# A change to a kernel

A Trainium2 kernel in raw Bass. Each change is traced through the code before it is run; then its result is given, and at the end why.

## The inputs

From the reference program:

~~~python
D_MODEL = 1024
BATCH = 1
SEQ = 512
DEPTH = 1
DEC_BATCH = 8
DEC_SEQ = 8
PAST_LEN = 256
PAGE_SIZE = 128
N_HEADS = 8
N_KV = 2
GROUP = N_HEADS // N_KV
HEAD_DIM = 64
ATTN_W = N_HEADS * HEAD_DIM
KV_W = N_KV * HEAD_DIM
CMP_LEN = 32
CMP_STRIDE = 16
SEL_LEN = 64
N_SEL = 8
WINDOW = 512
Q_BLOCK = 128
FORCE_BONUS = 1000.0
CONV_CH = D_MODEL // 2
CONV_WIDTH = 31
D_FF = 2816
FFN_CONV_WIDTH = 3
IN_W = ATTN_W + 6 * KV_W + 3 * N_HEADS + 2 * CONV_CH + 2 * D_MODEL
EPS = 1e-6
NEG = -1e30
TINY = 1e-30
kernel_name = "nsa_conformer_gated_hybrid_step"
~~~

The reference program's inputs, by name, type and shape:

~~~text
x_prompt: float32 [1, 512, 1024]
x_sample: float32 [8, 8, 1024]
cache_kv: float32 [1, 20, 128, 4, 2, 64]
state_kv_win: float32 [1, 8, 256, 2, 2, 64]
state_conv: float32 [1, 8, 30, 512]
state_ffn: float32 [1, 8, 2, 5632]
page_table: int32 [8, 2]
norm_mix_pre: float32 [1, 1024]
norm_mix_post: float32 [1, 1024]
norm_ffn_pre: float32 [1, 1024]
norm_ffn_post: float32 [1, 1024]
w_in: float32 [1, 1024, 4376]
w_phi_k: float32 [1, 2048, 64]
b_phi_k: float32 [1, 64]
w_phi_v: float32 [1, 2048, 64]
b_phi_v: float32 [1, 64]
w_attn_out: float32 [1, 512, 1024]
conv_w: float32 [1, 31, 512]
conv_b: float32 [1, 512]
conv_ln_g: float32 [1, 512]
conv_ln_b: float32 [1, 512]
w_conv_out: float32 [1, 512, 1024]
w_out: float32 [1, 1024, 1024]
w_up: float32 [1, 1024, 5632]
ffn_conv_w: float32 [1, 3, 5632]
ffn_conv_b: float32 [1, 5632]
w_down: float32 [1, 2816, 1024]
~~~

## The kernel

This version passes the check below. Parts that the changes do not touch are left out, as marked.

~~~python
from contextlib import ExitStack
import concourse.bass as bass
from concourse import mybir
F32 = mybir.dt.float32
F32R = mybir.dt.float32r
BF16 = mybir.dt.bfloat16
I32 = mybir.dt.int32
ALU = mybir.AluOpType
ACT = mybir.ActivationFunctionType
AX = mybir.AxisListType
P = 128
D = 1024
KT = D // P
SEQ = 512
DB, DT = 8, 8
NS = DB * DT
NT = SEQ + NS
TT = 5
HALF = NT // 2
PAST = 256
PAGE = 128
NPG = DB * PAST // PAGE
HEADS, KVH, G, HD = 8, 2, 4, 64
CL, CS = 32, 16
NCP = (SEQ - CL) // CS + 1
NCS = (PAST + DT - CL) // CS + 1
CC_T = SEQ + DB * PAST
NCALL = (CC_T - CL) // CS + 1
CH = 512
CT = CH // P
CW = 31
HIST = CW - 1
SB_S = HIST + DT
EXT = HIST + SEQ + DB * SB_S
FF = 2816
FT = FF // P
FW = 3
UEXT = 2 + SEQ + DB * (2 + DT)
CEXT = UEXT - 2
EPS = 1e-6
NEG = -1e30
TINY = 1e-30
OFF_KV = 512
OFF_GATE = OFF_KV + 6 * 128
OFF_GLU = OFF_GATE + 24
OFF_MRG = OFF_GLU + 2 * CH
IN_W = OFF_MRG + 2 * D
ROWS = [P] * 4 + [NS]
P_FW = 0
P_CW = P_FW + FW * 2 * FT
P_FB = P_CW + CW * CT
P_CB = P_FB + 2 * FT
P_GPRE = P_CB + CT
P_GFFN = P_GPRE + KT
P_LNG = P_GFFN + KT
P_LNB = P_LNG + CT
P_ALL = P_LNB + CT
S_GLU = 0
S_KV = S_GLU + 2 * CT
S_Q = S_KV + 6
S_GATE = S_Q + 4
S_G1 = S_GATE + 1
S_MRG = S_G1 + KT
S_OUT = S_MRG + 2 * KT
S_UP = S_OUT + KT
S_DOWN = S_UP + 2 * FT
S_END = S_DOWN + FT
MRG_DMAS = [1, 3]
KV_SLOT = (2, 3, 0, 4, 1, 5)
S_CMP_K = S_KV + 1
S_CST = S_KV + 4
S_TOK = S_Q
LN_MEAN, LN_XC, LN_SQ, LN_VAR, LN_TAKE = (49, 55), (50, 56), (51, 57), (61, 63), (62, 64)
SEQ_GROUPS = [(0, 3), (3, 3), (6, 2)]
AHEAD = 1
def slot_dmas(s):
    if S_Q <= s < S_GATE:
        return 2
    if S_MRG <= s < S_OUT:
        return MRG_DMAS[(s - S_MRG) % 2]
    if s == S_OUT + 1:
        return MRG_DMAS[1]
    return 1
def raw_value(s):
    return 16 * sum(slot_dmas(x) for x in range(s % 2, s + 1, 2))
UNITS = [(i, r, g, c) for i in (3, 2, 1, 0) for r in range(G) for c in (1, 2) for g in range(KVH)]
UNITS += [(4 + hf, 0, g, c) for hf in range(2) for c in (0, 1, 2) for g in range(KVH)]
NU = len(UNITS)
NPAIR = NU // 2
LAST = [max(n for n, u in enumerate(UNITS) if u[0] == q) for q in range(6)]
LN_ROOT, LN_NORM, LN_SWISH = NU, NU, NU + 4
FIRST = [min(n for n, u in enumerate(UNITS) if u[0] == q) for q in range(6)]
def place(q):
    return 3 - q if q < 4 else q
def width(n):
    q, _, _, c = UNITS[n]
    return (q + 1) * P if q < 4 else (DB * NCS if c == 0 else PAST + NS)
def build_layer(nc, x_prompt, x_sample, cache_kv, state_kv_win, state_conv, state_ffn, page_table,
# ... lines 99 to 104 left out
    with ctx:
        base = (nc.sbuf_base + 63) // 32 * 32
        def at(name, shape, dt, col):
            return nc.alloc_sbuf_tensor_at(name, shape, dt, offset=base + 4 * col)
        A = 0
        B = A + 2 * KT * NT
        C = B + 6 * 1024
        DD = C + 4 * NT
        E = DD + 6 * NT
        FV = E + TT * 768
        GK = FV + NPG * P
        H = GK + 2 * DB * PAST
        I = H + NPG * P
        J = I + 4096 + 2 * CC_T + 2 * 768
        K = J + CT * EXT + CT * NT + 8
# ... lines 120 to 132 left out
        gT = at("gT", [24, NT], F32, DD + 2 * NT)
# ... lines 134 to 136 left out
        phi = at("phi", [P, CL, P], F32, I)
        cc = at("cc", [P, 2, CS, CC_T // CS], F32, I + 4096)
        page = at("page", [P, 2, 768], F32, I + 4096 + 2 * CC_T)
        cst = at("cst", [P, 3, CH], F32, I + 4096 + 2 * CC_T)
# ... lines 141 to 152 left out
        ext = at("ext", [P, CT, EXT], F32, J)
        YC = J + CT * EXT + 8
# ... lines 155 to 186 left out
        def small(name, shape, dt=F32):
            cols = 1
            for d in shape[1:]:
                cols *= d
            if dt == BF16:
                cols = (cols + 1) // 2
            t = at(name, shape, dt, used[0])
            used[0] += (cols + 7) // 8 * 8
            return t
        ident = small("ident", [P, P])
# ... lines 197 to 230 left out
        ps = ctx.enter_context(nc.psum_tensor("ps", [P, 8, 512], F32))
        pf = ps[:, :, :].rearrange("p b n -> p (b n)")
        LO = 512 - HALF
        def pair(q, a=0, b=NT, m=P):
            return pf[0:m, 1024 * q + LO + a:1024 * q + LO + b]
        def sem(name):
            return ctx.enter_context(nc.semaphore(name))
# ... lines 238 to 240 left out
        slot_used = sem("slot_used")
# ... lines 242 to 245 left out
        bphi_in = sem("bphi_in")
        page_in = [sem("page_in0"), sem("page_in1")]
        phi_in = sem("phi_in")
        pool_init = sem("pool_init")
        const_ok = sem("const_ok")
        par_t = sem("par_t")
        par_ok = sem("par_ok")
# ... lines 253 to 267 left out
        past_ev = sem("past_ev")
# ... lines 269 to 280 left out
        gt_ok = sem("gt_ok")
# ... lines 282 to 284 left out
        ktok_t = sem("ktok_t")
        ktok_ok = sem("ktok_ok")
        cst_t = sem("cst_t")
        cst_ok = sem("cst_ok")
        cst_out = sem("cst_out")
        kv_out = sem("kv_out")
        win_out = sem("win_out")
        cmp_mm = sem("cmp_mm")
        cmp_ok = sem("cmp_ok")
# ... lines 294 to 395 left out
        def zps(i):
            q = 1024 * (i % 3)
            return pf[:, q:q + KT * ROWS[i]].rearrange("p (k t) -> p k t", t=ROWS[i])
        def mrg_step(b):
            return sum(MRG_DMAS[j % 2] for j in range(4) if (S_MRG + j) % 2 == b)
        def mrg_raw(j):
            return raw_value(S_MRG + j)
        def tap(c, l, part):
            w = par[:, P_CW + l * CT + c:P_CW + l * CT + c + 1]
            if part == 0:
                return w, ext[:, c, l:l + SEQ], yc[:, c, 0:SEQ]
            return (w, ext[:, c, HIST + SEQ:EXT].rearrange("p (b t) -> p b t", t=SB_S)[:, :, l:l + DT],
                    yc[:, c, SEQ:NT].rearrange("p (b t) -> p b t", t=DT))
        block = ctx.enter_context(nc.Block())
        @block.sync
        def _(sp):
            for i in range(4):
                sp.dma_start(x[:, i, :], x_prompt[0, i * P:(i + 1) * P, :]).then_inc(x_in[i], 16)
            sp.dma_start(x[0:NS, 4, :], xs_v).then_inc(x_in[4], 16)
            def ring_free(s):
                sp.wait_ge(hi_done, s - 1)
                sp.wait_ge(lo_done, s - 1)
            def col_tile(s, v, c0, n=P):
                if s >= 2:
                    ring_free(s)
                dst = rawk[:, s % 2] if n == P else raw[:, s % 2, 0:KT * n].rearrange("p (k n) -> p k n", n=n)
                sp.dma_start(dst, v[:, :, c0:c0 + n]).then_inc(raw_in[s % 2], 16)
            for c in range(CT):
                col_tile(S_GLU + 2 * c, w_in_v, OFF_GLU + CH + c * P)
# ... lines 425 to 432 left out
                    sp.dma_start(rawk[:, s % 2, :, g * HD:(g + 1) * HD], w_in_v[:, :, c0:c0 + HD])\
                      .then_inc(raw_in[s % 2], 16)
            col_tile(S_GATE, w_in_v, OFF_GATE, 24)
            for m in range(KT):
                col_tile(S_G1 + m, w_in_v, OFF_MRG + D + m * P)
            with sp.Fori(0, KT // 2) as i:
                for j in range(4):
                    b = (S_MRG + j) % 2
                    c1 = sp.snap((2 * i + j // 2 + 1) * P + (OFF_MRG if j % 2 == 0 else 0))
                    split = sp.snap(4 * i + (S_MRG + j - 1))
                    sp.wait_ge(lo_done, split)
                    if j % 2 == 0:
                        sp.dma_start(rawk[:, b], w_in_v[:, :, bass.ds(c1 - P, P)]).then_inc(raw_in[b], 16)
                    else:
                        for g in range(KVH):
                            sp.dma_start(rawk[g * HD:(g + 1) * HD, b, 0:G], w_ao_v[g, :, :, bass.ds(c1 - P, P)])\
                              .then_inc(raw_in[b], 16)
                        sp.dma_start(rawk[:, b, G:KT], w_co_v[:, :, bass.ds(c1 - P, P)]).then_inc(raw_in[b], 16)
            for half in range(2):
                for kc in range(KT // 2):
# ... lines 453 to 460 left out
            with sp.Fori(0, FT) as i:
                for j in range(2):
                    b = (S_UP + j) % 2
                    c1 = sp.snap((i + 1) * P + j * FF)
                    split = sp.snap(2 * i + (S_UP + j - 1))
                    sp.wait_ge(lo_done, split)
                    sp.dma_start(rawk[:, b], w_up_v[:, :, bass.ds(c1 - P, P)]).then_inc(raw_in[b], 16)
            for half in range(2):
                for kc in range(FT // 2):
# ... lines 470 to 473 left out
            for i in range(TT):
                sp.wait_ge(y_ok, i + 1)
                dst = y_prompt[0, i * P:(i + 1) * P, :] if i < 4 else ys_v
                sp.dma_start(dst, x1[0:ROWS[i], i, :]).then_inc(y_out, 16)
            sp.wait_ge(y_out, 16 * TT)
        @block.gpsimd
        def _(pool):
# ... lines 481 to 484 left out
            def fill(t, v):
                pool.wait_ge(pool_init, init[0])
                nc.gpsimd.memset(t, v).then_inc(pool_init, 1)
                init[0] += 1
            def select(t, op, fillv, b0, pattern, cm):
                pool.wait_ge(pool_init, init[0])
                nc.gpsimd.affine_select(out=t, in_=t, compare_op=op, fill=fillv, base=b0, pattern=pattern,
                                        channel_multiplier=cm).then_inc(pool_init, 1)
                init[0] += 1
            fill(ident[:, :], 0.0)
            select(ident[:, :], ALU.not_equal, 1.0, 0, [[-1, P]], 1)
            pool.wait_ge(pool_init, init[0])
            nc.gpsimd.tensor_copy(identb[:, :], ident[:, :]).then_inc(const_ok, 1)
            pool.wait_ge(ptab_in, 16)
            def load_page(n):
                if n >= 2:
                    pool.wait_ge(past_t, n - 1)
                    pool.wait_ge(vcopy, 2 * (n - 1))
                pg = pool.value_load(ptab[0:1, n:n + 1], min_val=0, max_val=cache_kv.shape[1] - 1)
                pool.dma_start(page[:, n % 2, 0:512], cache_v[bass.ds(pg, 1)].rearrange("a t n -> (a t) n"))\
                    .then_inc(page_in[n % 2], 16)
                pool.dma_start(page[:, n % 2, 512:768], swin_v[n]).then_inc(page_in[n % 2], 16)
            load_page(0)
            load_page(1)
# ... lines 509 to 532 left out
            nc.gpsimd.memset(mean_w[:, :], 1.0 / CH).then_inc(const_ok, 1)
            def load_phi(w):
                for g in range(KVH):
                    pool.dma_start(phi[g * HD:(g + 1) * HD, :, g * HD:(g + 1) * HD],
                                   w[0].rearrange("(l h) e -> h l e", h=HD)).then_inc(phi_in, 16)
            load_phi(w_phi_k)
            for g in range(KVH):
                for q, b in enumerate((b_phi_k, b_phi_v)):
                    pool.dma_start(bphi[g * HD:(g + 1) * HD, q:q + 1], b[0].unsqueeze(1)).then_inc(bphi_in, 16)
            for n in range(NPG):
                pool.wait_ge(page_in[n % 2], 32 * (n // 2 + 1))
                nc.gpsimd.tensor_copy(vsel[:, n, :], page[:, n % 2, 384:512]).then_inc(vcopy, 1)
                nc.gpsimd.tensor_copy(vwin[:, n, :], page[:, n % 2, 640:768]).then_inc(vcopy, 1)
                if n + 2 < NPG:
                    load_page(n + 2)
# ... lines 548 to 550 left out
                pool.wait_ge(kv_ok, j + 1)
                nc.gpsimd.tensor_copy(cc[:, j, :, 0:SEQ // CS],
                                      kvT[:, KV_SLOT[j], 0:SEQ].rearrange("p (a s) -> p s a", s=CS)).then_inc(cc_ok, 1)
            pool.wait_ge(cmp_mm, 1)
            load_phi(w_phi_v)
            for l in range(1, CW):
                pool.wait_ge(conv_prod, 2 * (l + 1))
                if l > 1:
# ... lines 559 to 574 left out
            for i in range(TT):
                src = x_prompt[0, i * P:(i + 1) * P, :] if i < 4 else xs_v
                pool.dma_start(x1[0:ROWS[i], i, :], src).then_inc(x1_in, 16)
            pool.wait_ge(slot_used, S_OUT)
            pool.wait_ge(kv_out, 16 * (4 * 2 + 1 + DB))
            pool.dma_start(sf[:, :], state_ffn[0].rearrange("b t f -> (b t) f")).then_inc(sf_in, 16)
# ... lines 581 to 598 left out
            pool.wait_ge(kv_out, 16 * (4 * 2 + 1 + DB))
            pool.wait_ge(cst_out, 16 * (1 + DB))
            pool.wait_ge(ffn_out, 32)
        @block.scalar
        def _(act):
# ... lines 604 to 615 left out
            def hi(s):
                act.wait_ge(raw_in[s % 2], raw_value(s))
                if s >= 2:
                    act.wait_ge(slot_used, s - 1)
                n = KT * 24 if s == S_GATE else 1024
                nc.scalar.copy(wh[:, s % 2, 0:n], raw[:, s % 2, 0:n]).then_inc(hi_done, 1)
            def z_high(i):
                m = ROWS[i]
                act.wait_ge(z_full, i + 1)
                nc.scalar.copy(zh[:, :, i * P:i * P + m], zps(i)).then_inc(zhi_ok, 1)
            act.wait_ge(rs_step, 1)
            nc.scalar.activation(ss[:, 0:1], ss[:, 0:1], ACT.Sqrt).then_inc(root_on, 1)
# ... lines 628 to 651 left out
            def cmp_bias(j):
                dst = (kcmp, vcmpT)[j]
                act.wait_ge(cmp_mm, j + 1)
                bk = 4
                nc.scalar.activation(dst[:, 0:NCP], ps[:, bk, 0:NCP], ACT.Identity, bias=bphi[:, j:j + 1])\
                    .then_inc(cmp_ok, 1)
                nc.scalar.activation(
                    dst[:, NCP:].rearrange("p (b n) -> p b n", n=NCS),
                    ps[:, bk, SEQ // CS:SEQ // CS + DB * PAST // CS].rearrange("p (b n) -> p b n", b=DB)[:, :, 0:NCS],
                    ACT.Identity, bias=bphi[:, j:j + 1]).then_inc(cmp_ok, 1)
            def state_rows_out():
                act.wait_ge(vcopy, 2 * NPG)
                act.wait_ge(cst_t, 1)
                nc.scalar.copy(cst[96:96 + HIST, 2, :], ps[0:HIST, 5, :]).then_inc(cst_ok, 1)
                for q, (_, nb) in enumerate(SEQ_GROUPS):
                    act.wait_ge(cst_t, q + 2)
                    nc.scalar.copy(cst[0:nb * SB_S, q, :], ps[0:nb * SB_S, (6, 7, 4)[q], :]).then_inc(cst_ok, 1)
                act.wait_ge(cst_ok, 4)
                act.dma_start(conv_prompt[0, 0], cst[96:96 + HIST, 2, :]).then_inc(cst_out, 16)
                for b in range(DB):
                    r0 = (b % 3) * SB_S + DT
                    act.dma_start(conv_sample[0, b], cst[r0:r0 + HIST, b // 3, :]).then_inc(cst_out, 16)
            def kv_rows(i):
                act.wait_ge(ktok_t, i + 1)
                b0 = (6 if i < 4 else 4) * 512
                nc.scalar.copy(ktok[0:ROWS[i], i, :], pf[0:ROWS[i], b0:b0 + 768]).then_inc(ktok_ok, 1)
            def kv_rows_out(i):
                act.wait_ge(ktok_ok, i + 1)
                act.dma_start(kvp_v[i * P:(i + 1) * P, :], ktok[:, i, 0:512]).then_inc(kv_out, 16)
                act.dma_start(winp_v[i * P:(i + 1) * P, :], ktok[:, i, 512:768]).then_inc(kv_out, 16)
            def conv_products(l0, l1):
                for l in range(l0, l1):
                    if l == 0:
                        act.wait_ge(hist_ok, 2 * CT)
                        act.wait_ge(glu_p, CT)
                        act.wait_ge(glu_ok, CT)
                    if l >= 4:
                        act.wait_ge(conv_3, l - 3)
                    for part in range(2):
                        w, src, dst = tap(CT - 1, l, part)
                        if l == 0:
                            nc.scalar.activation(dst, src, ACT.Identity, bias=par[:, P_CB + CT - 1:P_CB + CT],
                                                 scale=w).then_inc(conv_prod, 1)
                            continue
                        prod = cprod[:, l % 3, 0:SEQ] if part == 0 \
                            else cprod[:, l % 3, SEQ:NT].rearrange("p (b t) -> p b t", t=DT)
                        nc.scalar.activation(prod, src, ACT.Copy, scale=w).then_inc(conv_prod, 1)
            def cmp_exp(i):
                act.wait_ge(ce_in, i + 1)
                if i >= 1:
                    act.wait_ge(pc_ok, i)
                nc.scalar.activation(se[:, :, :], sc[:, :, :], ACT.Exp).then_inc(ce_ok, 1)
            for s in range(S_MRG):
                act.wait_ge(slot_used, s + 1)
                if s < S_MRG - 1:
                    hi(s + 2)
                e = s
                if s < S_KV:
                    if s % 2 == 0:
                        act.wait_ge(glu_p, s // 2)
                        act.wait_ge(glu_ok, s // 2)
                        nc.scalar.activation(sg[:, :], pair(e % 2), ACT.Sigmoid).then_inc(sg_ok, 1)
                elif s < S_Q:
                    nc.scalar.copy(kvT[:, KV_SLOT[s - S_KV], :], pair(e % 2)).then_inc(kv_ok, 1)
                elif s < S_GATE:
                    nc.scalar.mul(qT[:, s - S_Q, :], pair(e % 2), HD ** -0.5).then_inc(q_ok, 1)
                elif s == S_GATE:
                    nc.scalar.activation(gT[:, :], pair(e % 2, m=24), ACT.Sigmoid).then_inc(gt_ok, 1)
                else:
                    nc.scalar.activation(g1[:, s - S_G1, :], pair(e % 2), ACT.Sigmoid).then_inc(g1_ok, 1)
                if s == S_Q + 2:
                    cmp_bias(1)
                if s == S_CMP_K + 1:
                    act.wait_ge(bphi_in, 64)
                    cmp_bias(0)
                if S_CMP_K < s < S_MRG:
                    n = S_MRG - 1 - S_CMP_K
                    conv_products(CW * (s - S_CMP_K - 1) // n, CW * (s - S_CMP_K) // n)
                if s == S_CST:
                    state_rows_out()
                if s >= S_TOK and s < S_GATE:
                    kv_rows(s - S_TOK)
                    if s > S_TOK:
                        kv_rows_out(s - S_TOK - 1)
                if s == S_GATE - 1:
                    kv_rows(TT - 1)
                    kv_rows_out(TT - 2)
            act.wait_ge(q_ok, G)
            nc.scalar.copy(qs[:, :, :].rearrange("p h (b r t) -> p (h b) r t", r=G, t=DT),
                           qT[:, :, SEQ:NT].rearrange("p r (b t) -> p b r t", t=DT)).then_inc(qs_ok, 1)
            act.wait_ge(mid_t, 1)
            nc.scalar.copy(gtok[:, 0:4, :], ps[:, 5, 0:96].rearrange("p (i c) -> p i c", c=24)).then_inc(gtok_ok, 1)
            nc.scalar.copy(gtok[0:NS, 4, :], ps[0:NS, 5, 96:120]).then_inc(gtok_ok, 1)
            act.wait_ge(cst_out, 16 * (1 + DB))
            cmp_exp(0)
            act.wait_ge(conv_3, CW - 1)
            for n in range(NU + 7):
# ... lines 749 to 755 left out
                if 0 <= m < NU and m % 2:
# ... lines 757 to 760 left out
                    if q < 4:
                        nc.scalar.copy(pT_at[m % 4][:, 0:width(m)], ps[:, 4 + m % 2, 0:width(m)]).then_inc(pt_odd, 1)
                    elif c == 0:
                        nc.scalar.copy(pT_at[m % 4][0:DB * NCS, 0:P], ps[0:DB * NCS, 4 + m % 2, 0:P])\
                            .then_inc(pt_odd, 1)
                    else:
                        nc.scalar.copy(pT_at[m % 4][:, 0:PAST], ps[:, 4 + m % 2, 0:PAST]).then_inc(pt_half, 1)
                        nc.scalar.copy(pT_at[m % 4][0:NS, PAST:PAST + P], ps[0:NS, 4 + m % 2, PAST:PAST + P])\
                            .then_inc(pt_odd, 1)
                if n == 2:
                    act.wait_ge(vc_t, 1)
                    nc.scalar.copy(vcp[:, :], ps[0:NCP, 6, 256:256 + P]).then_inc(vc_ok, 1)
                    nc.scalar.copy(vcs[:, :], ps[0:DB * NCS, 6, 384:384 + P]).then_inc(vc_ok, 1)
                if n == 4:
                    hi(S_MRG + 1)
                if n == 5:
                    act.wait_ge(ktok_ok, TT)
                    act.dma_start(kvs_v, ktok[0:NS, TT - 1, 0:512]).then_inc(kv_out, 16)
                if 6 <= n < 6 + DB:
# ... lines 780 to 823 left out
            def square(i, half, s_end, junk_i, done):
                if half == 1 and i < TT - 1:
                    act.wait_ge(o_tile if s_end == S_UP else d_tile, i + 1)
                else:
                    act.wait_ge(slot_used, s_end)
                m = ROWS[i]
                nc.scalar.activation(junk_i[0:m], ps[0:m, (half * TT + i) % 8, :], ACT.Square,
                                     accum_out=ssh[0:m, half, i:i + 1]).then_inc(done, 1)
# ... lines 832 to 874 left out
            for kc in range(FT // 2):
                hi(S_DOWN + kc + 2)
                for q in range(2 * kc, min(2 * kc + 2, 11)):
                    act.wait_ge(ul_t, q + 1)
                    nc.scalar.copy(ustage[:, q * 512:(q + 1) * 512], ps[0:18, 5 + q % 3, :]).then_inc(ul_ev, 1)
            act.wait_ge(ffn_out, 32)
            act.wait_ge(gp2_in, 16)
            def root4(i):
                act.wait_ge(rs4_step, 2 * i + 2)
                m = ROWS[i]
                nc.scalar.activation(rstd[0:m, i:i + 1], ss[0:m, i:i + 1], ACT.Sqrt).then_inc(rs4, 1)
# ... lines 886 to 897 left out
        def _(dve):
            def lo(s):
                dve.wait_ge(hi_done, s + 1)
                n = KT * 24 if s == S_GATE else 1024
                nc.vector.tensor_tensor(wl[:, s % 2, 0:n], raw[:, s % 2, 0:n], wh[:, s % 2, 0:n].bitcast(F32),
                                        ALU.subtract).then_inc(lo_done, 1)
# ... lines 904 to 906 left out
            nc.vector.memset(ss[:, :], 0.0).then_inc(rs_step, 1)
            nc.vector.memset(ext[:, :, 0:HIST], 0.0).then_inc(ext0, 1)
            def z_low(i):
                m = ROWS[i]
                dve.wait_ge(zhi_ok, i + 1)
                nc.vector.tensor_tensor(zl[:, :, i * P:i * P + m], zps(i), zh[:, :, i * P:i * P + m].bitcast(F32),
                                        ALU.subtract).then_inc(z_ok, 1)
# ... lines 914 to 938 left out
            for hf in range(2):
                dve.wait_ge(scv_t, hf + 1)
                for c in range(CT):
                    b0 = HIST + SEQ + 4 * hf * SB_S
                    nc.vector.tensor_copy(
                        ext[:, c, b0:b0 + 4 * SB_S].rearrange("p (b t) -> p b t", t=SB_S)[:, :, 0:HIST],
                        ps[:, 4 + hf, c * 120:(c + 1) * 120].rearrange("p (b t) -> p b t", t=HIST)).then_inc(hist_ok, 1)
            def past(n):
                dve.wait_ge(past_t, n + 1)
                bk = 4 + n % 4
                a0 = (SEQ + n * P) // CS
                for j in range(2):
                    nc.vector.tensor_copy(cc[:, j, :, a0:a0 + P // CS],
                                          ps[:, bk, j * P:(j + 1) * P].rearrange("p (a s) -> p s a", s=CS))\
                        .then_inc(past_ev, 1)
                nc.vector.tensor_copy(kpast[:, :, n * P:(n + 1) * P],
                                      ps[:, bk, 256:512].rearrange("p (j t) -> p j t", j=2)).then_inc(past_ev, 1)
            def conv_taps(done, tiles, l0, l1):
                for l in range(l0, l1):
                    for part in range(2):
                        for n, c in enumerate(tiles):
                            w, src, dst = tap(c, l, part)
                            if l == 0:
                                if part == 0 and n == 0:
                                    dve.wait_ge(hist_ok, 2 * CT)
                                    dve.wait_ge(ext0, 1)
                                    dve.wait_ge(glu_p, tiles[-1] + 1)
                                    dve.wait_ge(glu_ok, tiles[-1] + 1)
                                nc.vector.tensor_scalar(dst, src, w, par[:, P_CB + c:P_CB + c + 1], ALU.mult,
                                                        ALU.add).then_inc(done, 1)
                            else:
                                dve.wait_ge(done, (2 * (l - 1) + part) * len(tiles) + n + 1)
                                nc.vector.scalar_tensor_tensor(dst, src, w, dst, ALU.mult, ALU.add)\
                                    .then_inc(done, 1)
            cstep = [0]
            def link(ins):
                cstep[0] += 1
                ins.then_inc(cs_step, 1)
                dve.wait_ge(cs_step, cstep[0])
            def cmp_soft(i):
                dve.wait_ge(cs_full, i + 1)
                link(nc.vector.tensor_tensor(
                    sc[:, :, :], ps[:, 7, 0:HEADS * 32].rearrange("p (h n) -> p h n", n=32)[:, :, 0:NCP],
                    cneg[:, 3 - i, :].unsqueeze(1).broadcast_to([P, HEADS, NCP]), ALU.add))
                link(nc.vector.tensor_reduce(cmax[:, :], sc[:, :, :], AX.X, ALU.max))
                nc.vector.tensor_tensor(sc[:, :, :], sc[:, :, :],
                                        cmax[:, :].unsqueeze(2).broadcast_to([P, HEADS, NCP]),
                                        ALU.subtract).then_inc(ce_in, 1)
# ... lines 987 to 999 left out
            def cmp_turn(i, hf):
                dve.wait_ge(pct_full, 2 * i + hf + 1)
                if i >= 2:
                    dve.wait_ge(pv_done, LAST[3 - (i - 2)] + 1)
                nc.vector.tensor_copy(pcT[:, i % 2, 4 * hf:4 * hf + 4, :].rearrange("p h t -> p (h t)"),
                                      ps[0:NCP, 7, :]).then_inc(pct_ok, 1)
            for s in range(S_MRG):
                if s < S_MRG - 1:
                    lo(s + 2)
                e = s
                if s < S_KV:
                    past(2 * s)
                    past(2 * s + 1)
                    if s % 2:
                        c = s // 2
                        dve.wait_ge(sg_ok, c + 1)
                        dve.wait_ge(slot_used, s + 1)
                        nc.vector.tensor_tensor(ext[:, c, HIST:HIST + SEQ], sg[:, 0:SEQ], pair(e % 2, 0, SEQ),
                                                ALU.mult).then_inc(glu_p, 1)
# ... lines 1019 to 1024 left out
                    s0 = S_GLU + 2 * (tiles[-1] + 1)
                    if s0 <= s < S_MRG:
                        conv_taps(done, tiles, CW * (s - s0) // (S_MRG - s0), CW * (s + 1 - s0) // (S_MRG - s0))
                if s == S_GATE:
                    dve.wait_ge(cst_out, 16 * (1 + DB))
                    cmp_soft(0)
            dve.wait_ge(gtok_ok, 2)
# ... lines 1032 to 1145 left out
            def gained(i, half, sq, out, gain, done):
                dve.wait_ge(sq, half * TT + i + 1)
                m = ROWS[i]
                cols = slice(half * 512, (half + 1) * 512)
                nc.vector.tensor_tensor(out[0:m, i, cols], ps[0:m, (half * TT + i) % 8, :], gain[0:m, cols],
                                        ALU.mult).then_inc(done, 1)
            def first_half(sq, pre):
                dve.wait_ge(sq, TT)
                nc.vector.tensor_scalar(ssh[:, 0, 0:4], ssh[:, 0, 0:4], 1.0 / D, EPS, ALU.mult, ALU.add)\
                    .then_inc(pre, 1)
                nc.vector.tensor_scalar(ssh[0:NS, 0, 4:5], ssh[0:NS, 0, 4:5], 1.0 / D, EPS, ALU.mult, ALU.add)\
                    .then_inc(pre, 1)
            def mean_square(i, sq, pre, step):
                m = ROWS[i]
                dve.wait_ge(sq, TT + i + 1)
                dve.wait_ge(pre, 2)
                nc.vector.scalar_tensor_tensor(ss[0:m, i:i + 1], ssh[0:m, 1, i:i + 1], 1.0 / D, ssh[0:m, 0, i:i + 1],
                                               ALU.mult, ALU.add).then_inc(step, 1)
                dve.wait_ge(step, 2 * i + 1)
                nc.vector.reciprocal(ss[0:m, i:i + 1], ss[0:m, i:i + 1]).then_inc(step, 1)
            def add_normed(i, src, rs, ev, ok):
                m = ROWS[i]
                dve.wait_ge(rs, i + 1)
                dve.wait_ge(ev, TT + i + 1)
                nc.vector.scalar_tensor_tensor(x1[0:m, i, :], src[0:m, i, :], rstd[0:m, i:i + 1], x1[0:m, i, :],
                                               ALU.mult, ALU.add).then_inc(ok, 1)
# ... lines 1172 to 1258 left out
        def _(pe):
            def three(out, a, b, start, stop):
                (ah, al), (bh, bl) = a, b
                nc.tensor.matmul(out, ah, bh, start=start, stop=False)
                nc.tensor.matmul(out, ah, bl, start=False, stop=False)
                return nc.tensor.matmul(out, al, bh, start=False, stop=stop)
            def tile(q, slot, k0, kn, src, m=P, view=None, halves=(0, 1)):
                for h in halves:
                    cols = slice(h * HALF, (h + 1) * HALF)
                    for k in range(kn):
                        if view is None:
                            w = (whk[:, slot, k0 + k, :], wlk[:, slot, k0 + k, :])
                        else:
                            w = (view[0][:, k, :], view[1][:, k, :])
                        last = three(pair(q, h * HALF, (h + 1) * HALF, m), w,
                                     (src[0][:, k, cols], src[1][:, k, cols]), k == 0, k == kn - 1)
                return last
# ... lines 1276 to 1281 left out
            def turn_x(src, full, taken):
                for k in range(KT):
                    if k >= 4:
                        pe.wait_ge(taken, k - 3)
                    for i in range(TT):
                        c0 = 1024 * (k % 4) + i * P
                        mm = nc.tensor.transpose(pf[:, c0:c0 + ROWS[i]], src[0:ROWS[i], i, k * P:(k + 1) * P],
                                                 ident[0:ROWS[i], 0:ROWS[i]])
                    mm.then_inc(full, 1)
                pe.wait_ge(taken, KT)
# ... lines 1292 to 1302 left out
            m = P_ALL - 2 * P
            nc.tensor.transpose(ps[:, 6, 2 * P:P_ALL], par_raw[0:m, 2, :], ident[0:m, 0:m]).then_inc(par_t, 1)
            pe.wait_ge(z_ok, 3)
            pe.wait_ge(scv_in, 32)
# ... lines 1307 to 1311 left out
            def past(n):
                pe.wait_ge(page_in[n % 2], 32 * (n // 2 + 1))
                if n == 0:
                    pe.wait_ge(hist_ok, 2 * CT)
                    pe.wait_ge(par_ok, 2)
                if n >= 4:
                    pe.wait_ge(past_ev, 3 * (n - 3))
                for j, c0 in enumerate((0, 128, 256, 512)):
                    mm = nc.tensor.transpose(ps[:, 4 + n % 4, j * P:(j + 1) * P], page[:, n % 2, c0:c0 + P],
                                             ident[:, :])
                mm.then_inc(past_t, 1)
            def compress(j, t0=0, t1=CL):
                if t0 == 0:
                    pe.wait_ge(phi_in, 32 * (j + 1))
                    pe.wait_ge(cc_ok, j + 1)
                    pe.wait_ge(past_ev, 3 * NPG)
                    if j == 1:
                        pe.wait_ge(cst_ok, 4)
                for t in range(t0, t1):
                    mm = nc.tensor.matmul(ps[:, 4, 0:NCALL], phi[:, t, :],
                                          cc[:, j, t % CS, t // CS:t // CS + NCALL],
                                          start=(t == 0), stop=(t == CL - 1))
                if t1 == CL:
                    mm.then_inc(cmp_mm, 1)
            def state_rows():
                for c in range(CT):
                    mm = nc.tensor.transpose(ps[0:HIST, 5, c * P:(c + 1) * P], ext[:, c, SEQ:SEQ + HIST], ident[:, :])
                mm.then_inc(cst_t, 1)
                for q, (b0, nb) in enumerate(SEQ_GROUPS):
                    if q == 2:
                        pe.wait_ge(cmp_ok, 2)
                    for c in range(CT):
                        c0 = HIST + SEQ + b0 * SB_S
                        mm = nc.tensor.transpose(ps[0:nb * SB_S, (6, 7, 4)[q], c * P:(c + 1) * P],
                                                 ext[:, c, c0:c0 + nb * SB_S], ident[:, :])
                    mm.then_inc(cst_t, 1)
            def kv_rows(i):
                if i == 0:
                    pe.wait_ge(kv_ok, 6)
                    pe.wait_ge(cst_ok, 4)
                elif i < 4:
                    pe.wait_ge(ktok_ok, i)
                else:
                    pe.wait_ge(cmp_ok, 4)
                for j in range(6):
                    c0 = (6 if i < 4 else 4) * 512 + j * P
                    mm = nc.tensor.transpose(pf[0:ROWS[i], c0:c0 + P], kvT[:, KV_SLOT[j], i * P:i * P + ROWS[i]], ident[:, :])
                mm.then_inc(ktok_t, 1)
            def cmp_scores(i):
                q0 = (3 - i) * P
                if i == 0:
                    pe.wait_ge(q_ok, G)
                    pe.wait_ge(ktok_ok, TT - 1)
                else:
                    pe.wait_ge(pct_ok, 2 * i)
                for h in range(HEADS):
                    g, r = h // G, h % G
                    if h == G:
                        pe.wait_ge(cs_half, i + 1)
                    mm = nc.tensor.matmul(ps[:, 7, h * 32:h * 32 + NCP], qT[g * HD:(g + 1) * HD, r, q0:q0 + P],
                                          kcmp[g * HD:(g + 1) * HD, 0:NCP], start=True, stop=True)
                    if h == G - 1:
                        mm.then_inc(cs_half, 1)
                mm.then_inc(cs_full, 1)
            z = (zh, zl)
            for s in range(S_MRG):
                pe.wait_ge(lo_done, s + 1)
                if s >= 2:
# ... lines 1380 to 1385 left out
                    elif t < S_Q:
                        pe.wait_ge(kv_ok, t - S_KV + 1)
                    elif t < S_GATE:
                        pe.wait_ge(q_ok, t - S_Q + 1)
                    elif t == S_GATE:
                        pe.wait_ge(gt_ok, 1)
                    else:
                        pe.wait_ge(g1_ok, t - S_G1 + 1)
                if s == S_GATE:
                    vh = wh[:, s % 2, 0:KT * 24].rearrange("p (k n) -> p k n", n=24)
                    vl = wl[:, s % 2, 0:KT * 24].rearrange("p (k n) -> p k n", n=24)
                    tile(s % 2, s % 2, 0, KT, z, 24, (vh, vl), (0,))
                    cmp_scores(0)
                    tile(s % 2, s % 2, 0, KT, z, 24, (vh, vl), (1,)).then_inc(slot_used, 1)
                elif s == 0:
                    pe.wait_ge(z_ok, 4)
                    tile(0, 0, 0, KT, z, halves=(0,))
                    pe.wait_ge(z_ok, TT)
                    tile(0, 0, 0, KT, z, halves=(1,)).then_inc(slot_used, 1)
                else:
                    tile(s % 2, s % 2, 0, KT, z).then_inc(slot_used, 1)
                if s < S_KV:
                    past(2 * s)
                    past(2 * s + 1)
                if s == S_CMP_K:
                    compress(0)
                if s == S_CST:
                    state_rows()
                if s >= S_TOK and s < S_GATE:
                    kv_rows(s - S_TOK)
                if s == S_Q + 1:
                    compress(1)
                if s == S_GATE - 1:
                    kv_rows(TT - 1)
            def cmp_turn(i, hf):
                if hf == 0:
                    pe.wait_ge(pc_ok, i + 1)
                else:
                    pe.wait_ge(pct_ok, 2 * i + 1)
                for h in range(4):
                    mm = nc.tensor.transpose(ps[0:NCP, 7, h * P:(h + 1) * P], sm[:, 4 * hf + h, :], ident[:, :])
                mm.then_inc(pct_full, 1)
# ... lines 1428 to 1634 left out
            def last_rows(half, kc):
                if half or kc > 5:
                    return
                pe.wait_ge(u_kept, 4 * FT)
                for q in range(2 * kc, min(2 * kc + 2, 11)):
                    if q >= 3:
                        pe.wait_ge(ul_ev, q - 2)
                    for t in range(4):
                        mm = nc.tensor.transpose(ps[0:18, 5 + q % 3, t * P:(t + 1) * P], ulast[:, 4 * q + t, :],
                                                 ident[:, :])
                    mm.then_inc(ul_t, 1)
# ... lines 1646 to 1648 left out
_INS = ["x_prompt", "x_sample", "cache_kv", "state_kv_win", "state_conv", "state_ffn", "page_table",
# ... lines 1650 to 1652 left out
_OUTS = [(1, SEQ, D), (DB, DT, D), (1, 1, SEQ, 4, KVH, HD), (1, DB, DT, 4, KVH, HD), (1, 1, SEQ, 2, KVH, HD),
         (1, DB, PAST + DT, 2, KVH, HD), (1, 1, HIST, CH), (1, DB, HIST, CH), (1, 1, FW - 1, 2 * FF),
         (1, DB, FW - 1, 2 * FF)]
def kernel(**inputs):
# ... lines 1657 to 1662 left out
    for name in _INS:
        a = _np.ascontiguousarray(inputs[name])
        arrays[f"in_{name}_dram"] = a
        args.append(nc.dram_tensor(f"in_{name}_dram", a.shape, _mybir.dt.from_np(a.dtype), kind="ExternalInput").ap())
    for i, shape in enumerate(_OUTS):
        args.append(nc.dram_tensor(f"out_{i}_dram", shape, _mybir.dt.float32, kind="ExternalOutput").ap())
# ... lines 1669 to 1672 left out
~~~

## The check

Each version is built for the chip and then run in the instruction-level simulator with its race detector on. The run must end, and the outputs must be finite and agree with the reference within bounds. A version can fail by a data race, a semaphore race, a deadlock, NaN or inf, wrong values, a read of memory that it has not written, or a refusal by the build. The simulator fills memory that was never written with NaN and refuses most reads of bytes that still belong to an earlier tile. The race detector takes semaphore waits and drains, with what follows from them, as order. Queue order serves between TensorE's matmuls and transposes, except in the row-tile case below; on another engine it does not order a compute instruction's write after an earlier compute instruction's read, whatever the distance. It also counts as data races, when nothing orders them, two engines on one PSUM bank and 32-partition quadrant, reads included; two matmuls from different row tiles of one tiling mode into one bank and quadrant; and two Pool instructions in which different Q7 cores both read or both write the same 16 partitions, the cores being counted from each operand's start partition. A wait on an engine's compute instruction covers its earlier compute instructions. Most reads of SBUF or PSUM bytes last written under another tensor's name are refused, padding included.

## Change 1, to the kernel above

~~~diff
--- before.py
+++ after.py
@@ -67,8 +67,9 @@
 S_END = S_DOWN + FT
 MRG_DMAS = [1, 3]
 KV_SLOT = (2, 3, 0, 4, 1, 5)
-S_CMP_K = S_KV + 1
-S_CST = S_KV + 4
+S_CMP_K = 2 * KT
+S_CMP_V = S_GATE
+S_CST = 2 * KT
 S_TOK = S_Q
 LN_MEAN, LN_XC, LN_SQ, LN_VAR, LN_TAKE = (49, 55), (50, 56), (51, 57), (61, 63), (62, 64)
 SEQ_GROUPS = [(0, 3), (3, 3), (6, 2)]
@@ -246,6 +247,7 @@
         bphi_in = sem("bphi_in")
         page_in = [sem("page_in0"), sem("page_in1")]
         phi_in = sem("phi_in")
+        phi_v_in = sem("phi_v_in")
         pool_init = sem("pool_init")
         const_ok = sem("const_ok")
         par_t = sem("par_t")
@@ -433,6 +435,10 @@
                     sp.dma_start(rawk[:, s % 2, :, g * HD:(g + 1) * HD], w_in_v[:, :, c0:c0 + HD])\
                       .then_inc(raw_in[s % 2], 16)
             col_tile(S_GATE, w_in_v, OFF_GATE, 24)
+            sp.wait_ge(cmp_mm, 1)
+            for g in range(KVH):
+                sp.dma_start(phi[g * HD:(g + 1) * HD, :, g * HD:(g + 1) * HD],
+                             w_phi_v[0].rearrange("(l h) e -> h l e", h=HD)).then_inc(phi_v_in, 16)
             for m in range(KT):
                 col_tile(S_G1 + m, w_in_v, OFF_MRG + D + m * P)
             with sp.Fori(0, KT // 2) as i:
@@ -551,8 +557,6 @@
                 pool.wait_ge(kv_ok, j + 1)
                 nc.gpsimd.tensor_copy(cc[:, j, :, 0:SEQ // CS],
                                       kvT[:, KV_SLOT[j], 0:SEQ].rearrange("p (a s) -> p s a", s=CS)).then_inc(cc_ok, 1)
-            pool.wait_ge(cmp_mm, 1)
-            load_phi(w_phi_v)
             for l in range(1, CW):
                 pool.wait_ge(conv_prod, 2 * (l + 1))
                 if l > 1:
@@ -659,21 +663,23 @@
                     dst[:, NCP:].rearrange("p (b n) -> p b n", n=NCS),
                     ps[:, bk, SEQ // CS:SEQ // CS + DB * PAST // CS].rearrange("p (b n) -> p b n", b=DB)[:, :, 0:NCS],
                     ACT.Identity, bias=bphi[:, j:j + 1]).then_inc(cmp_ok, 1)
-            def state_rows_out():
+            def state_rows_out(q):
                 act.wait_ge(vcopy, 2 * NPG)
-                act.wait_ge(cst_t, 1)
-                nc.scalar.copy(cst[96:96 + HIST, 2, :], ps[0:HIST, 5, :]).then_inc(cst_ok, 1)
-                for q, (_, nb) in enumerate(SEQ_GROUPS):
-                    act.wait_ge(cst_t, q + 2)
-                    nc.scalar.copy(cst[0:nb * SB_S, q, :], ps[0:nb * SB_S, (6, 7, 4)[q], :]).then_inc(cst_ok, 1)
-                act.wait_ge(cst_ok, 4)
-                act.dma_start(conv_prompt[0, 0], cst[96:96 + HIST, 2, :]).then_inc(cst_out, 16)
-                for b in range(DB):
-                    r0 = (b % 3) * SB_S + DT
-                    act.dma_start(conv_sample[0, b], cst[r0:r0 + HIST, b // 3, :]).then_inc(cst_out, 16)
+                act.wait_ge(cst_t, q + 1)
+                if q == 0:
+                    nc.scalar.copy(cst[96:96 + HIST, 2, :], ps[0:HIST, 5, :]).then_inc(cst_ok, 1)
+                    return
+                n = SEQ_GROUPS[q - 1][1] * SB_S
+                nc.scalar.copy(cst[0:n, q - 1, :], ps[0:n, 5, :]).then_inc(cst_ok, 1)
+                if q == 3:
+                    act.wait_ge(cst_ok, 4)
+                    act.dma_start(conv_prompt[0, 0], cst[96:96 + HIST, 2, :]).then_inc(cst_out, 16)
+                    for b in range(DB):
+                        r0 = (b % 3) * SB_S + DT
+                        act.dma_start(conv_sample[0, b], cst[r0:r0 + HIST, b // 3, :]).then_inc(cst_out, 16)
             def kv_rows(i):
                 act.wait_ge(ktok_t, i + 1)
-                b0 = (6 if i < 4 else 4) * 512
+                b0 = 6 * 512
                 nc.scalar.copy(ktok[0:ROWS[i], i, :], pf[0:ROWS[i], b0:b0 + 768]).then_inc(ktok_ok, 1)
             def kv_rows_out(i):
                 act.wait_ge(ktok_ok, i + 1)
@@ -715,11 +721,9 @@
                     nc.scalar.copy(kvT[:, KV_SLOT[s - S_KV], :], pair(e % 2)).then_inc(kv_ok, 1)
                 elif s < S_GATE:
                     nc.scalar.mul(qT[:, s - S_Q, :], pair(e % 2), HD ** -0.5).then_inc(q_ok, 1)
-                elif s == S_GATE:
-                    nc.scalar.activation(gT[:, :], pair(e % 2, m=24), ACT.Sigmoid).then_inc(gt_ok, 1)
-                else:
+                elif s >= S_G1:
                     nc.scalar.activation(g1[:, s - S_G1, :], pair(e % 2), ACT.Sigmoid).then_inc(g1_ok, 1)
-                if s == S_Q + 2:
+                if s == S_CMP_V + 1:
                     cmp_bias(1)
                 if s == S_CMP_K + 1:
                     act.wait_ge(bphi_in, 64)
@@ -727,15 +731,15 @@
                 if S_CMP_K < s < S_MRG:
                     n = S_MRG - 1 - S_CMP_K
                     conv_products(CW * (s - S_CMP_K - 1) // n, CW * (s - S_CMP_K) // n)
-                if s == S_CST:
-                    state_rows_out()
-                if s >= S_TOK and s < S_GATE:
+                if S_CST <= s < S_CST + 4:
+                    state_rows_out(s - S_CST)
+                if S_TOK <= s < S_TOK + TT:
                     kv_rows(s - S_TOK)
                     if s > S_TOK:
                         kv_rows_out(s - S_TOK - 1)
-                if s == S_GATE - 1:
-                    kv_rows(TT - 1)
-                    kv_rows_out(TT - 2)
+                if s == S_GATE:
+                    act.wait_ge(ktok_t, TT)
+                    nc.scalar.activation(gT[:, :], pair(e % 2, m=24), ACT.Sigmoid).then_inc(gt_ok, 1)
             act.wait_ge(q_ok, G)
             nc.scalar.copy(qs[:, :, :].rearrange("p h (b r t) -> p (h b) r t", r=G, t=DT),
                            qT[:, :, SEQ:NT].rearrange("p r (b t) -> p b r t", t=DT)).then_inc(qs_ok, 1)
@@ -945,7 +949,7 @@
                         ps[:, 4 + hf, c * 120:(c + 1) * 120].rearrange("p (b t) -> p b t", t=HIST)).then_inc(hist_ok, 1)
             def past(n):
                 dve.wait_ge(past_t, n + 1)
-                bk = 4 + n % 4
+                bk = 4 + n % 2
                 a0 = (SEQ + n * P) // CS
                 for j in range(2):
                     nc.vector.tensor_copy(cc[:, j, :, a0:a0 + P // CS],
@@ -1007,9 +1011,9 @@
                 if s < S_MRG - 1:
                     lo(s + 2)
                 e = s
+                if s < NPG:
+                    past(s)
                 if s < S_KV:
-                    past(2 * s)
-                    past(2 * s + 1)
                     if s % 2:
                         c = s // 2
                         dve.wait_ge(sg_ok, c + 1)
@@ -1025,7 +1029,7 @@
                     s0 = S_GLU + 2 * (tiles[-1] + 1)
                     if s0 <= s < S_MRG:
                         conv_taps(done, tiles, CW * (s - s0) // (S_MRG - s0), CW * (s + 1 - s0) // (S_MRG - s0))
-                if s == S_GATE:
+                if s == S_G1 + 3:
                     dve.wait_ge(cst_out, 16 * (1 + DB))
                     cmp_soft(0)
             dve.wait_ge(gtok_ok, 2)
@@ -1314,54 +1318,51 @@
                 if n == 0:
                     pe.wait_ge(hist_ok, 2 * CT)
                     pe.wait_ge(par_ok, 2)
-                if n >= 4:
-                    pe.wait_ge(past_ev, 3 * (n - 3))
+                if n >= 2:
+                    pe.wait_ge(past_ev, 3 * (n - 1))
                 for j, c0 in enumerate((0, 128, 256, 512)):
-                    mm = nc.tensor.transpose(ps[:, 4 + n % 4, j * P:(j + 1) * P], page[:, n % 2, c0:c0 + P],
+                    mm = nc.tensor.transpose(ps[:, 4 + n % 2, j * P:(j + 1) * P], page[:, n % 2, c0:c0 + P],
                                              ident[:, :])
                 mm.then_inc(past_t, 1)
             def compress(j, t0=0, t1=CL):
                 if t0 == 0:
-                    pe.wait_ge(phi_in, 32 * (j + 1))
+                    pe.wait_ge((phi_in, phi_v_in)[j], 32)
                     pe.wait_ge(cc_ok, j + 1)
                     pe.wait_ge(past_ev, 3 * NPG)
                     if j == 1:
-                        pe.wait_ge(cst_ok, 4)
+                        pe.wait_ge(cmp_ok, 2)
                 for t in range(t0, t1):
                     mm = nc.tensor.matmul(ps[:, 4, 0:NCALL], phi[:, t, :],
                                           cc[:, j, t % CS, t // CS:t // CS + NCALL],
                                           start=(t == 0), stop=(t == CL - 1))
                 if t1 == CL:
                     mm.then_inc(cmp_mm, 1)
-            def state_rows():
+            def state_rows(q):
+                if q == 0:
+                    pe.wait_ge(past_ev, 3 * NPG)
+                    n, c0 = HIST, SEQ
+                else:
+                    pe.wait_ge(cst_ok, q)
+                    b0, nb = SEQ_GROUPS[q - 1]
+                    n, c0 = nb * SB_S, HIST + SEQ + b0 * SB_S
                 for c in range(CT):
-                    mm = nc.tensor.transpose(ps[0:HIST, 5, c * P:(c + 1) * P], ext[:, c, SEQ:SEQ + HIST], ident[:, :])
+                    mm = nc.tensor.transpose(ps[0:n, 5, c * P:(c + 1) * P], ext[:, c, c0:c0 + n], ident[:, :])
                 mm.then_inc(cst_t, 1)
-                for q, (b0, nb) in enumerate(SEQ_GROUPS):
-                    if q == 2:
-                        pe.wait_ge(cmp_ok, 2)
-                    for c in range(CT):
-                        c0 = HIST + SEQ + b0 * SB_S
-                        mm = nc.tensor.transpose(ps[0:nb * SB_S, (6, 7, 4)[q], c * P:(c + 1) * P],
-                                                 ext[:, c, c0:c0 + nb * SB_S], ident[:, :])
-                    mm.then_inc(cst_t, 1)
             def kv_rows(i):
                 if i == 0:
                     pe.wait_ge(kv_ok, 6)
-                    pe.wait_ge(cst_ok, 4)
-                elif i < 4:
+                else:
                     pe.wait_ge(ktok_ok, i)
-                else:
-                    pe.wait_ge(cmp_ok, 4)
                 for j in range(6):
-                    c0 = (6 if i < 4 else 4) * 512 + j * P
+                    c0 = 6 * 512 + j * P
                     mm = nc.tensor.transpose(pf[0:ROWS[i], c0:c0 + P], kvT[:, KV_SLOT[j], i * P:i * P + ROWS[i]], ident[:, :])
                 mm.then_inc(ktok_t, 1)
             def cmp_scores(i):
                 q0 = (3 - i) * P
                 if i == 0:
                     pe.wait_ge(q_ok, G)
-                    pe.wait_ge(ktok_ok, TT - 1)
+                    pe.wait_ge(ktok_ok, TT)
+                    pe.wait_ge(cmp_ok, 2)
                 else:
                     pe.wait_ge(pct_ok, 2 * i)
                 for h in range(HEADS):
@@ -1394,9 +1395,7 @@
                 if s == S_GATE:
                     vh = wh[:, s % 2, 0:KT * 24].rearrange("p (k n) -> p k n", n=24)
                     vl = wl[:, s % 2, 0:KT * 24].rearrange("p (k n) -> p k n", n=24)
-                    tile(s % 2, s % 2, 0, KT, z, 24, (vh, vl), (0,))
-                    cmp_scores(0)
-                    tile(s % 2, s % 2, 0, KT, z, 24, (vh, vl), (1,)).then_inc(slot_used, 1)
+                    tile(s % 2, s % 2, 0, KT, z, 24, (vh, vl)).then_inc(slot_used, 1)
                 elif s == 0:
                     pe.wait_ge(z_ok, 4)
                     tile(0, 0, 0, KT, z, halves=(0,))
@@ -1404,19 +1403,18 @@
                     tile(0, 0, 0, KT, z, halves=(1,)).then_inc(slot_used, 1)
                 else:
                     tile(s % 2, s % 2, 0, KT, z).then_inc(slot_used, 1)
-                if s < S_KV:
-                    past(2 * s)
-                    past(2 * s + 1)
+                if s < NPG:
+                    past(s)
                 if s == S_CMP_K:
                     compress(0)
-                if s == S_CST:
-                    state_rows()
-                if s >= S_TOK and s < S_GATE:
+                if S_CST <= s < S_CST + 4:
+                    state_rows(s - S_CST)
+                if S_TOK <= s < S_TOK + TT:
                     kv_rows(s - S_TOK)
-                if s == S_Q + 1:
+                if s == S_CMP_V:
                     compress(1)
-                if s == S_GATE - 1:
-                    kv_rows(TT - 1)
+                if s == S_G1 + 2:
+                    cmp_scores(0)
             def cmp_turn(i, hf):
                 if hf == 0:
                     pe.wait_ge(pc_ok, i + 1)
~~~

### Trace

1. Diff, hunk by hunk.
- Constants: KT=8, so S_KV=8, S_Q=14, S_GATE=18, S_G1=19, S_MRG=27. S_CMP_K goes 9→16, S_CST goes 12→16, and S_CMP_V=18 is new.
- New semaphore `phi_v_in`.
- SP: `wait_ge(cmp_mm, 1)` and two `phi` DMAs after slot 18.
- Pool: its wait on `cmp_mm` and `load_phi(w_phi_v)` go.
- ACT: `state_rows_out(q)` is split over s=16..19, all from bank 5. `kv_rows` always uses banks 6/7 and its fifth call is at s=18. The gT sigmoid moves after it. `cmp_bias(1)` moves to s=19.
- DVE: `past(s)` once per slot, in banks 4/5. `cmp_soft(0)` moves to s=22.
- PE: the matching `past`, `compress`, `state_rows` and `kv_rows`. `cmp_scores(0)` moves to s=21.

2. Page pipeline. PE `past(n)` writes bank 4+n%2 and waits `past_ev` 3*(n-1). For n=2 that is 3, the three copies of page 0. For n=15 it is 42, fourteen pages (0..13), so page 13 has left bank 5. Earlier users of the banks: `scv_t` used 4 and 5, read under `hist_ok` 8, awaited at n=0. The z groups in banks 4/5 are covered by `z_ok` TT before `tile(0,...)` finishes. Bank 6 parameters fall under `par_ok` 2.

3. Can the slower pages hang? `load_page(15)` waits `past_t` 14, from PE s=13, and `vcopy` 28. PE s=15 then waits for page 15. DVE s=15 runs `lo(17)` first, needing `hi(17)` on ACT s=15, which needs slot_used 16, incremented before PE's `past(15)`. No cycle. After page 15, Pool does the cc copies with `kv_ok` 1 and 2, available from ACT s=8 and 9. `compress(0)` at s=16 gets cc_ok 1 and past_ev 48.

4. SP's new wait. Slots 17 and 18 are issued before `sp.wait_ge(cmp_mm, 1)`. Slot 18 needs hi_done 17 and lo_done 17, both of slot 16, made in iteration 14. `compress(0)` follows tile 16 and needs no slot past 17. SP therefore moves on, and slot 19 comes afterwards. PE s=18 waits `phi_v_in` 32 with slot 18 already loaded: no deadlock.

5. Is phi safe? The reads of w_phi_k finish before `cmp_mm` 1, since the matmul carries the increment. PE itself waited `phi_in` 32, so the Pool DMAs have landed too. Each semaphore has two DMAs and is awaited at the full 32, matching the rule of the Trainium skill's DMA page that only the full count means landed. The new DMA is a plain copy with a contiguous last dim: 64 partitions of 32 runs, far below the descriptor limit, and HWDGE may do it because nothing casts (assuming float32 weights, as the F32 phi and the same Pool copy suggest). Off-diagonal bytes stay as they were.

6. Bank 4. `compress(0)` waits past_ev 48. ACT reads the bank at s=17 (`cmp_ok` 1, 2), and `compress(1)` waits cmp_ok 2. ACT reads again at s=19 under cmp_mm 2, giving cmp_ok 4. The old `pe.wait_ge(cmp_ok, 4)` went with the edit; does a later PE user of bank 4 or of vcmpT lack it? At s=22, t=20, PE waits `g1_ok` 2, an ACT instruction of s=20, and that covers `cmp_bias(1)`. Ordered.

7. Bank 5. `state_rows(0)` waits past_ev 48; q=1,2,3 wait cst_ok 1,2,3. Rows: n=30 from column SEQ; 114 from 542; 114 from 656; 76 from 770, ending at 846 = EXT. ACT waits cst_t q+1 and writes cst[96:126,2], then groups 0, 1, 2. PE no longer waits cst_ok 4; the next bank 5 use printed is `mid_t` after the loop, and g1_ok 2 covers the ACT copy at s=19 as well. ext is complete: PE has waited the glu semaphores for t≤7 by s=9.

8. cst lies on page. ACT's first cst write waits vcopy 32 for Pool's reads. cst_t 1 covers PE's transposes of all pages. The DMAs out follow cst_ok 4. Cyclic waits at s=16: PE goes compress(0), state_rows(0), kv_rows(2); ACT goes state_rows_out(0), kv_rows(2). kv_rows(2) needs ktok_ok 2 from ACT s=15. At s=18 PE needs cst_ok 2 and ktok_ok 4, both from ACT s=17. All resolve.

9. Banks 6/7 for kv_rows. Nothing else uses them from the end of setup until s=21. kv_rows(0) waits kv_ok 6, and i≥1 waits ktok_ok i. `cmp_scores(0)` in bank 7 waits ktok_ok 5, so the fifth read is over. It also waits q_ok 4 and, for kcmp, cmp_ok 2. The two row tiles stay separated by cs_half.

10. gT sits at DD+2*NT. If kvT starts at DD (its line is left out), that is slot 2, KV_SLOT[0]. Remaining readers are PE's kv_rows(4) and Pool's cc copy j=0. `act.wait_ge(ktok_t, TT)` orders the first. The second is ordered too, because PE passed cc_ok 1 before kv_rows(4). pair(0) is kept until gt_ok, awaited by PE at s=20.

11. conv_products: n=10; s=17 gives taps 0..2, s=18 gives 3..5, s=26 gives 27..30, all 31 in total. l≥4 waits conv_3 l-3, and Pool can advance from conv_prod alone. Pool's removed wait: its first conv instruction waits conv_prod 4, behind ACT's cmp_bias(0), so cmp_mm 1 still precedes it.

12. DVE s=22: cst_out 144 comes from ACT s=19; cs_full 1 comes from PE s=21, which needs lo(21), done at DVE s=19. If sc overlays cc or phi, cs_full covers compress(1) by PE order, and cst_out covers cst. kv_rows_out still runs for 0..3, eight increments. The placements of sc, ktok, kcmp, cprod, x1 and g1 are left out, as are the bodies around turn and values, so they are not judged.

13. Weighing: no fault follows from the printed lines. The riskiest new access is SP's overwrite of phi, closed by `sp.wait_ge(cmp_mm, 1)` and `phi_v_in`. Next come the reuses of banks 4 and 5 without cmp_ok 4 and cst_ok 4, closed by the `g1_ok` waits. The forecast is a pass, the doubt being hidden overlays.

Verdict before the run: it passes the check (chance of passing: 85 in 100).

### Result

The version passed the check. It also gave the right result on a Trainium2 chip.

## Why change 1 passed

A near version failed with a data race:

~~~text
RaceCondition: Single-core race (core 0)
READ(kvT_57) without proper synchronization with prior op WRITE(gT_62) which is Activation instruction #84, but this READ is only synchronized with Activation instructions through #80.
Prior Instruction I-1331 : ACT Activation out=[dt.float32@gT_62_set:[[576, 24], [1, 576]]] in=[dt.float32@ps_set+224:[[4096, 24], [1, 576]], 0, 1, 0] func=ActivationFunctionType.Sigmoid  update:S[gt_ok]++1
[cut]
~~~

From that version to this one:

~~~diff
--- before.py
+++ after.py
@@ -722,7 +722,5 @@
                 elif s < S_GATE:
                     nc.scalar.mul(qT[:, s - S_Q, :], pair(e % 2), HD ** -0.5).then_inc(q_ok, 1)
-                elif s == S_GATE:
-                    nc.scalar.activation(gT[:, :], pair(e % 2, m=24), ACT.Sigmoid).then_inc(gt_ok, 1)
-                else:
+                elif s >= S_G1:
                     nc.scalar.activation(g1[:, s - S_G1, :], pair(e % 2), ACT.Sigmoid).then_inc(g1_ok, 1)
                 if s == S_CMP_V + 1:
@@ -740,4 +738,7 @@
                     if s > S_TOK:
                         kv_rows_out(s - S_TOK - 1)
+                if s == S_GATE:
+                    act.wait_ge(ktok_t, TT)
+                    nc.scalar.activation(gT[:, :], pair(e % 2, m=24), ACT.Sigmoid).then_inc(gt_ok, 1)
             act.wait_ge(q_ok, G)
             nc.scalar.copy(qs[:, :, :].rearrange("p h (b r t) -> p (h b) r t", r=G, t=DT),
~~~

The place most easily broken is `gT` on top of `kvT`. `gT` starts at `DD + 2 * NT`, and the message pairs a write of `gT` with a later read of `kvT`, so the bytes are shared. The rule, from the check and the message, is that a reader of the old tensor must be ordered before the overwrite.

In the kernel before the change, `kv_rows(TT - 1)` ran on PE at s=17. The sigmoid sat behind the slot_used 19 that tile 18 gives, so that wait covered the transposes.

The change runs `kv_rows(4)` at s=18, after tile 18's `then_inc(slot_used, 1)`. In the near version ACT wrote `gT` after waiting only for slot_used 19 and its own `hi(20)`, while PE's transposes of `kvT` could still be due. The message says the read was synchronized with Activation only through #80, and the write is #84. The reader's engine is cut, but the other printed reads of that `kvT` slot come before tile 18's increment, which leaves PE's `kv_rows(4)`. It waits for `ktok_ok` 4, from ACT's copy at s=17; two DMA starts and the copy of `hi(20)` lie between that copy and the sigmoid, which fits #80 and #84.

Here the sigmoid follows `act.wait_ge(ktok_t, TT)`. The fifth `ktok_t` comes with the last transpose of `kv_rows(4)`. Pool's copy of `kvT` into `cc` is covered through it as well: PE passed `cc_ok` 1 in `compress(0)`.

Other reuses hold by `sp.wait_ge(cmp_mm, 1)` for `phi`, and by `cmp_ok`, `cst_ok`, `past_ev` and the `g1_ok` waits for banks 4 and 5.

The trace in hindsight. The forecast was right. Step 10 decided it: it named `gT` over `kvT`, PE's `kv_rows(4)` as a remaining reader, and the `ktok_t` wait that orders it. The placement of `kvT` in step 10 was conditional on a left-out line; the near version's message confirms the overlap. Step 13 ranked the `phi` overwrite above this hazard. Step 5 assumed float32 weights, and step 12 left the placements of `sc`, `ktok` and others open; the pass settles these for this check, and the chip gave the right result too.

To carry over. When work on one engine moves behind the semaphore increment that used to cover it, look for overlaid tensors whose overwrite relied on that increment, and find a wait that covers the last moved read.
